# A change to a kernel

A Trainium2 kernel in Tile. Each change is traced through the code before it is run; then its result is given, and at the end why.

## The inputs

From the reference program:

~~~python
D_MODEL = 1024
BATCH = 1
SEQ = 512
DEPTH = 1
CHUNK = 64
MAX_STREAM_CHUNKS = 64
POOL_WINDOWS = (2, 4, 8, 16)
POOL_GROUPS = len(POOL_WINDOWS)
D_POOL = D_MODEL // 2
POOL_GW = D_POOL // POOL_GROUPS
D_CONV = D_MODEL // 2
CONV_WIDTH = 31
N_HEADS = 8
QK_NOPE = 64
QK_ROPE = 32
V_HEAD = 64
Q_LORA = 384
KV_LORA = 256
ROPE_THETA = 10000.0
Q_BLOCK = 128
N_BRANCH = 3
OFF_CONV = D_POOL
OFF_Q = OFF_CONV + 2 * D_CONV
OFF_KV = OFF_Q + Q_LORA
OFF_KR = OFF_KV + KV_LORA
OFF_GATE = OFF_KR + QK_ROPE
D_IN = OFF_GATE + N_BRANCH * D_MODEL
IN_SPLITS = (OFF_CONV, OFF_Q, OFF_KV, OFF_KR, OFF_GATE)
N_EXPERTS = 16
N_GROUPS = 4
EXPERTS_PER_GROUP = N_EXPERTS // N_GROUPS
TOPK_GROUPS = 1
TOP_K = 2
D_EXPERT = 512
MOE_BLOCK = 128
D_PLE = 256
DEEPNORM_ALPHA = (2 * DEPTH) ** 0.25
DEEPNORM_BETA = (8 * DEPTH) ** -0.25
LN_EPS = 1e-5
RMS_EPS = 1e-6
DEPTH_2 = 2
N_EVEN = (DEPTH_2 + 1) // 2
N_ODD = DEPTH_2 // 2
ALPHA = (2 * DEPTH_2) ** 0.25
BETA = (8 * DEPTH_2) ** -0.25
def setup_inputs(seed=0):
    out = dict(first_inputs(seed))
    for name, value in second_inputs(seed + 1).items():
        if name != "x":
            out[name + "_2"] = value
    return out
def setup_inputs(seed=0):
    import zlib
    import numpy as np
    out = dict(_drawn_inputs(seed))
    spreads = {}
    factors = {'conv_ln_b': 3.173,
     'q_norm_g': 5.097,
     'kv_norm_g': 4.255,
     'ssm_conv_b_2': 8.0,
     'ssm_d_2': 3.714,
     'ssm_norm_g_2': 8.0,
     'ffn_conv_b_2': 8.0}
    for name, (base, spread) in spreads.items():
        noise = np.random.default_rng([zlib.crc32(name.encode()), seed]).standard_normal(out[name].shape)
        drawn = base * np.exp(spread * noise) if base else spread * noise
        out[name] = jnp.asarray(drawn.astype(out[name].dtype))
    for name, factor in factors.items():
        out[name] = (out[name] * factor).astype(out[name].dtype)
    return out
~~~

## The kernel

This version passes the check below. Parts that the changes do not touch are left out, as marked.

~~~python
import heapq
from collections import deque
from contextlib import ExitStack
from itertools import chain, islice
import concourse.bass as bass
import concourse.tile as tile
from concourse import mybir
F32 = mybir.dt.float32
F32R = mybir.dt.float32r
BF16 = mybir.dt.bfloat16
I32 = mybir.dt.int32
AF = mybir.ActivationFunctionType
# ... lines 13 to 17 left out
S = 512
D = 1024
NT = S // P
# ... lines 21 to 38 left out
def drain(gen):
    for _ in gen:
        pass
class Prog:
    def __init__(self, ctx, tc, a, out):
# ... lines 44 to 55 left out
        self.put_off, self.busy, self.order = [], False, 0
# ... lines 57 to 67 left out
    def after(self, us, fn, key=None):
        heapq.heappush(self.put_off, (self.clock + us, self.order, fn, key))
        self.order += 1
    def step(self):
        _, _, fn, key = heapq.heappop(self.put_off)
# ... lines 73 to 76 left out
    def tick(self, us):
        self.clock += us
        if not self.busy:
            while self.spread and self.clock >= self.spread_at:
                self.spread_at = max(self.spread_at, self.clock - 2.0) + self.spread_gap
                self.spread.popleft()()
            while self.put_off and self.put_off[0][0] <= self.clock:
                self.step()
    def flush(self, key=None):
        while self.put_off and (key is None or any(p[3] == key for p in self.put_off)):
            self.step()
    def weave(self, main, fill, ratio):
        credit, t = 0.0, self.clock
        for _ in main:
            credit += (self.clock - t) * ratio
            while credit > 0.0:
# ... lines 93 to 97 left out
    def new_x(self):
        self.x = [self.f4(F32R, name="x") for _ in range(4)]
# ... lines 100 to 148 left out
    def split(self, hi, lo, src, scale=None):
# ... lines 150 to 182 left out
    def ahead(self, gen, n):
        q = deque()
        for x in gen:
            q.append(x)
            if len(q) > n:
                yield q.popleft()
        while q:
            yield q.popleft()
    def primed(self, gen, n):
# ... lines 192 to 195 left out
        yield from gen
# ... lines 197 to 222 left out
    def a_first(self, wts):
        ps = [self.psum() for _ in wts]
# ... lines 225 to 242 left out
    def b_tiles(self, w, col, n=512):
        ps = [self.psum()[:, :n] for _ in range(NT)]
# ... lines 245 to 250 left out
        for tt in range(NT):
# ... lines 252 to 289 left out
    def finish(self, w, korder, lhs, h, alpha, gb, post, scales=None):
# ... lines 291 to 293 left out
        st = [self.small([P, 2, 6], "fst", bufs=5) for _ in range(NT)]
# ... lines 295 to 298 left out
        for half in range(2):
            ko = korder[half]
            first, last = ko[0], ko[-1] + 1
            ps = [self.psum() for _ in range(NT)]
            n = len(ko) - (4 if half else 1)
            for _ in range(n):
# ... lines 305 to 308 left out
            ks = [x for _ in range(len(ko) - n) for x in next(seq)]
# ... lines 310 to 323 left out
    def ffn(self, l, h, post):
# ... lines 325 to 328 left out
        with self.tc.tile_pool(name=f"ffn{l}", bufs=1) as fp:
# ... lines 330 to 347 left out
            for i in range(NF):
                if i == 0:
                    first = deque(self.a_first([next(seq) for _ in range(4)]))
# ... lines 351 to 357 left out
                hid.append((hh, hl))
# ... lines 359 to 375 left out
    def thin(self, sp, w, then):
# ... lines 377 to 383 left out
        for k in range(KD):
            for i, x in enumerate(self.xk(k)):
# ... lines 386 to 397 left out
    def ssm(self, h, post):
# ... lines 399 to 402 left out
        with self.tc.tile_pool(name="ssm", bufs=1) as sp:
# ... lines 404 to 406 left out
            def steps(raw):
# ... lines 408 to 424 left out
                self.after(11.0, lambda: sums(dA.rearrange("p t h -> p (t h)")))
            def sums(dA):
# ... lines 427 to 447 left out
            xsf = [self.f4p.tile([P, 2, SSM_W], F32, name="xs", tag="f4") for _ in range(2)]
# ... lines 449 to 461 left out
            first = self.a_first([next(seq) for _ in range(4)])
# ... lines 463 to 541 left out
            ya = [self.f4(F32R, name="ya") for _ in range(4)]
            def shortconv():
                seq = self.a_seq([(w, o + i * P, KD, 1) for i in range(8) for o in (1024, 2048, 0)])
                for i in range(8):
                    ps = yield from self.a_gen(next(seq), self.xk, KD)
                    ch = T([P, S], "tmp", bufs=4)
                    nc.scalar.copy(ch, ps)
                    ps = yield from self.a_gen(next(seq), self.xk, KD)
# ... lines 550 to 552 left out
                    for tap, sh in ((1, 1), (0, 2)):
                        nc.vector.scalar_tensor_tensor(cc[:, sh:], ch[:, :S - sh], self.cv("scw", tap * 8 + i), cc[:, sh:],
                                                       op0=OP.mult, op1=OP.add)
                    ps = yield from self.a_gen(next(seq), self.xk, KD)
                    nc.vector.tensor_tensor(cc, cc, ps, op=OP.mult)
                    self.split(ya[i // 4][:, i % 4, :], ya[2 + i // 4][:, i % 4, :], cc)
            fill = shortconv()
            for _ in range(14):
                next(fill)
            self.flush()
            self.weave(scan(), fill, 3.2)
            drain(fill)
            def gated(tt, half, ps):
                th = T([P, S], "tmp", bufs=4)
                nc.scalar.activation(th, ps, AF.Tanh, scale=0.5)
                nc.vector.scalar_tensor_tensor(th, th, 1.0, ps, op0=OP.add, op1=OP.mult)
                xg = xs(tt)[:, half * 512:(half + 1) * 512]
                nc.vector.tensor_tensor(xg, xg, th, op=OP.mult)
                ssq = self.small([P, 1], "ssq")
                nc.scalar.activation(th, xg, AF.Square, scale=0.5, accum_out=ssq)
                nc.vector.tensor_scalar(ssq, ssq, 1.0 / 512.0, None, op0=OP.mult)
                rs = self.small([P, 1], "zrs")
                self.rsqrt(rs, ssq, LN_EPS)
                nc.vector.tensor_scalar(xg, xg, rs, 0.5, op0=OP.mult, op1=OP.mult)
            for tt, ps in enumerate(self.b_tiles(w, 3072)):
                gated(tt, 0, ps)
            for tt, ps in self.b_rows(w, 3072 + 512):
                gated(tt, 1, ps)
                self.after(6.0, lambda tt=tt: self.to_xT(xs(tt), tt))
            gb = self.ln_rows(a["ln_mix_g_2"][0], a["ln_mix_b_2"][0], sp, "bc")
            lhs = lambda k, sl: (ya[k // 4][:, k % 4, sl], ya[2 + k // 4][:, k % 4, sl]) if k < 8 else \
                self.xs(k - 8, sl)
            sc = lambda k: None if k < 8 else [self.cv("sng", k - 8 + q) for q in range(2)]
            k0, k1 = list(range(0, 8, 2)), list(range(8, 16, 2))
            fin = self.finish(wo, [k0 + k1, k1 + k0], lhs, h, ALPHA_2, gb, post, sc)
            for _ in range(16):
                next(fin)
            self.flush()
            drain(fin)
    def rope_tables(self, sp):
        nc = self.nc
        v = nc.vector
        tmp = sp.tile([P, S], F32, name="z", tag="z", bufs=2)
        pi = tmp[:, 192:192 + NT].bitcast(I32)
        nc.sync.dma_start(pi, self.a["positions"].rearrange("b (t p) -> p (b t)", p=P))
        pf = tmp[:, 200:200 + NT]
        v.tensor_copy(pf, pi)
        fr = tmp[:, 208:224]
        for j in range(16):
            nc.gpsimd.memset(fr[:, j:j + 1], ROPE_THETA ** (-2.0 * j / 32))
        SH = [P, NT, 16]
        ang, n, r = (tmp[:, i * 64:(i + 1) * 64].rearrange("p (t j) -> p t j", j=16) for i in range(3))
        v.tensor_tensor(ang, pf[:, :, None].to_broadcast(SH), fr[:, None, :].to_broadcast(SH), op=OP.mult)
        v.tensor_scalar(n, ang, 1.0 / TWO_PI, MAGIC, op0=OP.mult, op1=OP.add)
        v.tensor_scalar(n, n, MAGIC, None, op0=OP.subtract)
        v.scalar_tensor_tensor(r, n, -TP1, ang, op0=OP.mult, op1=OP.add)
        v.scalar_tensor_tensor(r, n, -TP2, r, op0=OP.mult, op1=OP.add)
        v.scalar_tensor_tensor(r, n, -TP3, r, op0=OP.mult, op1=OP.add)
        def wrap(x):
            v.tensor_scalar(n, x, PI_LO, -TWO_PI, op0=OP.is_gt, op1=OP.mult)
            v.tensor_tensor(x, x, n, op=OP.add)
            v.tensor_scalar(n, x, -PI_LO, TWO_PI, op0=OP.is_lt, op1=OP.mult)
            v.tensor_tensor(x, x, n, op=OP.add)
            v.tensor_scalar(x, x, PI_LO, -PI_LO, op0=OP.min, op1=OP.max)
        cs = sp.tile([P, NT, 2, 16], F32, name="cs")
        sn = sp.tile([P, NT, 2, 16], F32, name="sn")
        wrap(r)
        nc.scalar.activation(sn[:, :, 1, :], r, AF.Sin)
        v.tensor_scalar(sn[:, :, 0, :], sn[:, :, 1, :], -1.0, None, op0=OP.mult)
        v.tensor_scalar(r, r, TWO_PI / 4, None, op0=OP.add)
        wrap(r)
        nc.scalar.activation(cs[:, :, 0, :], r, AF.Sin)
        v.tensor_copy(cs[:, :, 1, :], cs[:, :, 0, :])
        return cs, sn
    def rope(self, sp, out, x, cs, sn, n):
        v = self.nc.vector
        xv = x.rearrange("p h (s j) -> p h s j", j=16)
        t = out.rearrange("p h (s j) -> p h s j", j=16)
        u = sp.tile([P, 4, 2, 16], F32, name="rpu", tag="rpu", bufs=1)[:, :n]
        v.tensor_tensor(t, xv, cs[:, None, :, :].to_broadcast([P, n, 2, 16]), op=OP.mult)
        for s in range(2):
            v.tensor_tensor(u[:, :, s, :], xv[:, :, 1 - s, :], sn[:, None, s, :].to_broadcast([P, n, 16]), op=OP.mult)
# ... lines 635 to 641 stand in the diff
            ps = self.psum()[:8, :P]
            self.tr(ps, sm, self.ident)
            r = sp.tile([P, S], F32, name="rsum", tag="rsum", bufs=1)
            t = r[0:8, 0:P]
            nc.scalar.copy(t, ps)
            d = self.dram.tile([2, S], F32, name=f"rows{self.pairs}")
            self.pairs += 1
            nc.gpsimd.dma_start(d.rearrange("j (t q) -> (j t) q", q=P), t)
            for j in range(2):
                nc.gpsimd.dma_start(r[j * 64:(j + 1) * 64, :], d[j:j + 1, :].to_broadcast([64, S]))
            return lambda: scale(pr, r)
        for i in range(n + 2):
# ... lines 654 to 660 stand in the diff
                nc.vector.tensor_reduce(mx, sc[:, :nk], axis=AX.X, op=OP.max, negate=True)
# ... lines 662 to 681 stand in the diff
    def mixer(self, x, h, post):
        nc, a, tc = self.nc, self.a, self.tc
        v = nc.vector
        w = a["w_in"][0]
        hd = self.dram.tile([S, D], F32, name="hin")
        with tc.tile_pool(name="mix", bufs=1) as sp:
            T = lambda shape, name, dt=F32, bufs=1: sp.tile(shape, dt, name=name, tag=name, bufs=bufs)
            tmp = lambda dt=F32: T([P, S], "tmp", dt, bufs=5)
            h0 = self.new_h()
            gb = self.f4p.tile([P, 2, D], F32, name="gb", tag="f4")
            for tt in range(NT):
                nc.sync.dma_start(h0[tt], x[tt * P:(tt + 1) * P, :])
                if tt < 2:
                    self.row(gb[:, tt, :], a[("ln_in_g", "ln_in_b")[tt]], D)
            for tt in range(NT):
                st = self.small([P, 2, 6], "fst", bufs=5)
                for q in range(2):
                    v.bn_stats(st[:, q, :], h0[tt][:, q * 512:(q + 1) * 512])
                self.ln_apply(h0[tt], st, gb)
                self.after(0.0, lambda tt=tt: self.to_xT(h0[tt], tt), ("x", tt))
            cqh, cql, ckv = self.f4(F32R, "cqh"), self.f4(F32R, "cql"), self.f4(F32R, "ckv")
            kr = T([P, NT, 32], "kr")
            def latent(ps, n, scale, hi, lo, tt, wait):
                t, u = tmp(), tmp()
                sq = self.small([P, 1], "lsq")
                nc.scalar.activation(t[:, :n], ps[:, :n], AF.Square, accum_out=sq)
                rs = self.small([P, 1], "lrs")
                v.tensor_scalar(sq, sq, 1.0 / n, None, op0=OP.mult)
                self.rsqrt(rs, sq, RMS_EPS)
                if scale != 1.0:
                    v.tensor_scalar(rs, rs, scale, None, op0=OP.mult)
                nc.scalar.activation(u[:, :n], ps[:, :n], AF.Copy, scale=rs)
                def turn():
                    pt = self.psum().rearrange("p (k c) -> p k c", c=P)
                    m = n // P
                    for k in range(m):
                        self.tr(pt[:, k, :], u[:, k * P:(k + 1) * P], self.ident)
                    sl = slice(tt * P, (tt + 1) * P)
                    self.split(hi[:, :m, sl], lo[:, :m, sl], pt[:, :m, :])
                self.after(wait, turn)
            for tt, ps in self.b_rows(w, 1536, 384):
                if tt == 0:
                    params = self.param_loads()
                latent(ps, 384, 96.0 ** -0.5, cqh, cql, tt, 5.0)
            for tt in range(NT):
                nc.sync.dma_start(hd[tt * P:(tt + 1) * P, :], h0[tt])
            self.param_columns(params)
            cs, sn = self.rope_tables(sp)
            for tt, ps in enumerate(self.b_tiles(w, 1920, 288)):
                self.rope(sp, kr[:, tt:tt + 1, :], ps[:, 256:288].rearrange("p (h j) -> p h j", h=1),
                          cs[:, tt], sn[:, tt], 1)
                latent(ps, 256, 1.0, ckv[:, 0:2], ckv[:, 2:4], tt, 4.0 + 2.5 * tt)
            self.ye = self.dram.tile([2 * S + CAP, D], F32, name="ye")
            z = tmp()
            nc.gpsimd.memset(z, 0.0)
            for half in range(2):
                nc.sync.dma_start(self.ye[:2 * S, half * 512:(half + 1) * 512].rearrange("(a p) c -> p a c", p=P),
                                  z[:, None, :].to_broadcast([P, 2 * NT, 512]))
            oa = self.f4(F32, "oa")
            def heads_weights(g):
                wq = self.b_chunk(a["w_uq"][0], 0, g * 384, [self.cv("qng", k) for k in range(2)], n=384)
                wq += self.b_chunk(a["w_uq"][0], 2, g * 384, [self.cv("qng", 2)], n=384, kt=1)
                return wq, self.b_chunk(a["w_ukv"][0], 0, g * 512, [self.cv("kng", k) for k in range(2)])
            def project(wq, wk):
                qT, kT = T([P, 4, S], "qT"), T([P, 4, S], "kT")
                vt = T([P, NT, 2, 256], "vt", F32R)
                def turn(src, dst, sl):
                    pt = self.psum().rearrange("p (k c) -> p k c", c=P)
                    for j in range(4):
                        self.tr(pt[:96, j, :], src[:, j, :], self.ident)
                    nc.scalar.copy(dst[:96, :, sl], pt[:96])
                for tt in range(NT):
                    sl = slice(tt * P, (tt + 1) * P)
                    pq, pk = self.psum()[:, :384], self.psum()
                    for k, wh, wl in wq:
                        self.mm3(pq, cqh[:, k, sl], cql[:, k, sl], wh, wl, k == 0, k == 2)
                    for k, wh, wl in wk:
                        self.mm3(pk, ckv[:, k, sl], ckv[:, 2 + k, sl], wh, wl, k == 0, k == 1)
                    pq = pq.rearrange("p (h j) -> p h j", j=96)
                    pk = pk.rearrange("p (h j) -> p h j", j=128)
                    qt, kt = T([P, 4, 96], "qt", bufs=2), T([P, 4, 96], "kt", bufs=2)
                    nc.scalar.copy(qt[:, :, 0:64], pq[:, :, 0:64])
                    self.rope(sp, qt[:, :, 64:96], pq[:, :, 64:96], cs[:, tt], sn[:, tt], 4)
                    nc.scalar.copy(kt[:, :, 0:64], pk[:, :, 0:64])
                    nc.gpsimd.tensor_copy(kt[:, :, 64:96], kr[:, tt:tt + 1, :].to_broadcast([P, 4, 32]))
                    y, x = vt[:, tt], pk.rearrange("p (n j) c -> p n j c", j=2)[:, :, :, 64:128]
                    nc.scalar.copy(y[:, :, 64:192].rearrange("p n (j c) -> p n j c", c=64), x)
                    for j in range(2):
                        v.tensor_tensor(y[:, :, 192 * j:192 * j + 64], x[:, :, j, :],
                                        y[:, :, 64 + 64 * j:128 + 64 * j].bitcast(F32), op=OP.subtract)
                    self.after(2.0, lambda qt=qt, sl=sl: turn(qt, qT, sl))
                    self.after(2.0, lambda kt=kt, sl=sl: turn(kt, kT, sl))
                return qT, kT, vt
            def heads(g, qT, kT, vt):
                def scores(j, tt):
                    nk = (tt + 1) * P
                    sc = self.psum()
                    self.mm(sc[:, :nk], qT[:96, j, tt * P:(tt + 1) * P], kT[:96, j, :nk], start=True, stop=False)
                    self.mm(sc[:, nk - P:nk], self.identb, self.chunkm, start=False, stop=True)
                    return sc
                def keys_down(pt, tt):
                    n, d = min(tt + 1, 2), 256 if tt == NT - 1 else 0
                    c = tt * P - d
                    self.split(*(t[:, c:c + 384 * n].rearrange("p (k c) -> p k c", c=384)[:, :, d:d + P] for t in pa),
                               pt[:, :n, :])
                    if tt >= 2:
                        c = (tt - 2) * P
                        self.split(*(pb[:, o + c:o + c + (tt - 1) * P].rearrange("p (k c) -> p k c", c=P) for o in (0, 512)),
                                   pt[:, 2:tt + 1, :])
# ... lines 791 to 798 stand in the diff
                    o = oa[j * 64:(j + 1) * 64, 2 * g + n, :]
                    nc.scalar.copy(o, po[(1 - j) * 64:(2 - j) * 64, :])
                    v.tensor_tensor(o, o, po[j * 64:(j + 1) * 64, :], op=OP.add)
                def scale(n, r):
                    o = oa[:, 2 * g + n, :]
                    v.tensor_tensor(o, o, r, op=OP.mult)
                return self.attend(sp, range(4), scores, keys_down, mix, scale)
            acc = [self.hp.tile([P, 2, S], F32, name="macc", tag="h")]
            pa = [self.hp.tile([P, D], F32R, name="pta", tag="h") for _ in range(2)]
            pb = self.hp.tile([P, D], F32R, name="ptb", tag="h")
            am = lambda m: acc[m // 2][:, m % 2, :]
            conv = []
            self.spread_gap = 2.2
            def gate(b, m, wt, out):
                ps = yield from self.a_gen(wt, self.xk, KD)
                nc.scalar.activation(out, ps, AF.Tanh, scale=0.5, bias=self.bg[:, b * 8 + m:b * 8 + m + 1])
            def branch(b, xh, xl, proj, ms=range(8)):
                seq = self.a_seq([it for m in ms for it in [(w, 2208 + b * D + m * P, KD, 1), (proj, m * P, 4, 1)]])
                for m in ms:
                    t = tmp()
                    yield from gate(b, m, next(seq), t)
                    ps = yield from self.a_gen(next(seq), lambda k: (xh[:, k, :], xl[:, k, :]), 4)
                    if b == 0:
                        v.scalar_tensor_tensor(am(m), t, 1.0, ps, op0=OP.add, op1=OP.mult)
                    else:
                        v.scalar_tensor_tensor(t, t, 1.0, ps, op0=OP.add, op1=OP.mult)
                        nc.gpsimd.tensor_tensor(am(m), am(m), t, op=OP.add)
                    yield
            def channels(c):
                seq = self.a_seq([(w, o + c * P, KD, 1) for o in (512, 1024)])
                pa = yield from self.a_gen(next(seq), self.xk, KD)
                pg = yield from self.a_gen(next(seq), self.xk, KD)
                z = T([P, S], "z", bufs=2)
                nc.scalar.activation(z, pg, AF.Tanh, scale=0.5)
                v.scalar_tensor_tensor(z, z, 1.0, pa, op0=OP.add, op1=OP.mult)
                ca = T([P, S], "cacc", bufs=4)
                nc.scalar.activation(ca, z, AF.Copy, scale=self.cv("cw", 30 * 4 + c))
                conv.append(ca)
                def tap(k):
                    sh = 30 - k
                    return lambda: v.scalar_tensor_tensor(ca[:, sh:], z[:, :S - sh], self.cv("cw", k * 4 + c), ca[:, sh:],
                                                          op0=OP.mult, op1=OP.add)
                self.spread.extend(tap(k) for k in range(29, -1, -1))
                self.spread.append(lambda: nc.scalar.activation(ca, ca, AF.Identity, scale=0.5, bias=self.cv("cb", c)))
            def pooled(g, seq, pwh, pwl, poh, pol):
                pu = yield from self.a_gen(next(seq), self.xk, KD)
                u = tmp()
                nc.scalar.copy(u, pu)
                cur = u
                for st in range(g + 1):
                    sh = 1 << st
                    nx = tmp()
                    nc.gpsimd.tensor_copy(nx[:, :sh], cur[:, :sh])
                    nc.gpsimd.tensor_tensor(nx[:, sh:], cur[:, sh:], cur[:, :S - sh], op=OP.add)
                    cur = nx
                win = 2 << g
                e = self.small([P, 16], "pe")
                v.tensor_tensor(e[:, :win], cur[:, :win], self.inv16[:, :win], op=OP.mult)
                v.tensor_tensor(e[:, :win], e[:, :win], u[:, :win], op=OP.subtract)
                v.scalar_tensor_tensor(u, cur, 1.0 / win, u, op0=OP.mult, op1=OP.subtract)
                v.tensor_copy(u[:, :win], e[:, :win])
                uh, ul = tmp(F32R), tmp(F32R)
                self.split(uh, ul, u)
                def project():
                    ps = self.psum()
                    self.mm3(ps, pwh[:, g, :], pwl[:, g, :], uh, ul, True, True)
                    self.split(poh[:, g, :], pol[:, g, :], ps, scale=self.cv("psc", g))
                self.after(5.0 + 2.0 * g, project, "pool")
            def pools():
                pwh, pwl = self.wsplit(self.raw(a["pool_w"][0].rearrange("g c d -> (g c) d"), 4, P))
                seq = self.a_seq([(w, 0, KD, 4)], 1)
                for g in range(4):
                    yield from pooled(g, seq, pwh, pwl, poh, pol)
            first = channels(0)
            next(first)
            weights = [heads_weights(0)]
            drain(first)
            self.flush()
            poh, pol = self.f4(F32R, "poh"), self.f4(F32R, "pol")
            def more():
                weights.append(heads_weights(1))
                yield
            fills = [chain(channels(1), pools(), more()),
                     chain(channels(2), channels(3), branch(0, poh, pol, a["pool_proj"][0], range(2)))]
            for g in range(2):
                qkv = project(*weights[g])
                self.flush("pool")
                self.weave(heads(g, *qkv), fills[g], 1.9)
                drain(fills[g])
            acc += [self.hp.tile([P, 2, S], F32, name="macc", tag="h") for _ in range(3)]
# ... lines 889 to 905 left out
            def turn_back(t, sl):
                if not pn:
                    pn.extend(self.psum() for _ in range(4))
# ... lines 909 to 918 left out
            while self.spread:
# ... lines 920 to 940 left out
            for tt in range(NT):
                nc.sync.dma_start(h[tt], hd[tt * P:(tt + 1) * P, :])
            ko = list(range(0, KD, 2))
            emb, at = self.embed(), len(ko) * NT
            for i, _ in enumerate(self.finish(a["w_out"][0], [ko, ko], self.xs, h, ALPHA_1, gb, post)):
                if i == NT or i >= at:
                    next(emb)
    def fox(self, h, post):
# ... lines 949 to 951 left out
        with self.tc.tile_pool(name="fox", bufs=1) as sp:
# ... lines 953 to 955 left out
            vs = [self.f4p.tile([P, 8, 256], F32R, name="v", tag="f4") for _ in range(NT)]
# ... lines 957 to 964 left out
            def steps(raw):
                x = T(HV, "fx")
                nc.vector.tensor_tensor(x, raw, self.rows16["bf"][:, None, :].to_broadcast(HV), op=OP.add)
                m = T(HV, "fm")
                nc.vector.scalar_tensor_tensor(m, x, -1.0, x, op0=OP.mult, op1=OP.min)
                e = T(HV, "fe")
                nc.scalar.activation(e, m, AF.Exp)
                self.log1p(sp, m, e, HV)
                lf = T(HV, "lf")
                nc.vector.scalar_tensor_tensor(lf, x, 0.0, m, op0=OP.min, op1=OP.subtract)
                self.after(7.0, lambda: sums(lf))
            def sums(lf):
                pc = self.psum()[:, :64].rearrange("p (t h) -> p t h", h=16)
                self.mm(pc, self.upper, lf, start=True, stop=False)
                for c in range(NT - 1):
                    self.mm(pc[:, c + 1:, :], self.ones, lf[:, c:c + 1, :].to_broadcast([P, NT - 1 - c, 16]),
                                     start=False, stop=c == NT - 2)
                hi = T(HV, "cumh", F32R)
                nc.scalar.copy(hi, pc)
                nc.vector.tensor_tensor(cum[:, :, 16:32], pc, hi.bitcast(F32), op=OP.subtract)
                nc.vector.tensor_copy(cum[:, :, 0:16], hi.bitcast(F32))
                self.after(1.5, turn_sums)
            def turn_sums():
                pr = self.psum()[:32, :]
                for c in range(NT):
                    self.tr(pr[:, c * P:(c + 1) * P], cum[:, c, :], self.ident)
                nc.scalar.copy(cp, pr)
                nc.scalar.mul(cn, pr, -1.0)
            fl = T(HV, "fl")
            for tt, ps in self.b_rows(w, 2048 + 768, 272):
                values(tt, 768, ps[:, :256])
                nc.vector.tensor_copy(fl[:, tt, :], ps[:, 256:])
            steps(fl)
            for c in (0, 384):
                for tt, ps in enumerate(self.b_tiles(w, 2048 + c, 384)):
                    values(tt, c, ps)
            self.flush()
            of = [self.f4(name="of") for _ in range(2)]
            seq = self.a_seq([(w, o + i * P, KD, 1) for i in range(8) for o in (0, 1024)])
            part = {(nm, i, j): (T([P, S], f"{nm}1{i}{j}", F32R), T([P, S], f"{nm}2{i}{j}", F32R))
                    for nm in "qk" for i in range(2) for j in range(2)}
            for i in range(2):
                for j in range(2):
                    nc.scalar.copy(part["q", i, j][1][64:96, :], cp)
                    nc.scalar.copy(part["k", i, j][1][96:, :], cn)
            made = [0, 0]
            def qk(n):
                for nm in "qk":
                    ps = yield from self.a_gen(next(seq), self.xk, KD)
                    while made[1] < 8 * (n - 1):
                        yield True
                    for j in range(2):
                        src = ps[j * 64:(j + 1) * 64, :]
                        t1, t2 = part[nm, n % 2, j]
                        hd = self.sel2[:, 2 * n + j:2 * n + j + 1].to_broadcast([32, S])
                        if nm == "q":
                            self.split(t1[0:64, :], t1[64:, :], src, scale=0.125)
                            nc.gpsimd.tensor_copy(t2[0:64, :], t1[0:64, :])
                            nc.gpsimd.tensor_copy(t2[96:, :], hd)
                        else:
                            self.split(t1[0:64, :], t2[0:64, :], src)
                            nc.gpsimd.tensor_copy(t1[64:, :], t1[0:64, :])
                            nc.gpsimd.tensor_copy(t2[64:96, :], hd)
                    made[0] = n if nm == "k" else n - 1
                    yield
            ph, pl = T([P, 1664], "ph", F32R), T([P, 1664], "pl", F32R)
            def block(t, tt):
                d = 256 if tt == NT - 1 else 0
                c = tt * P - d
                return t[:, c:c + 384 * (tt + 1)].rearrange("p (k c) -> p k c", c=384)[:, :, d:d + P]
            def scores(hd, tt):
                nk = (tt + 1) * P
                sc = self.psum()
                for i in range(2):
                    q, k = (part[nm, hd // 2 % 2, hd % 2][i] for nm in "qk")
                    self.mm(sc[:, :nk], q[:, tt * P:(tt + 1) * P], k[:, :nk], start=i == 0, stop=False)
                self.mm(sc[:, nk - P:nk], self.identb, self.causal, start=False, stop=True)
                return sc
            def keys_down(pt, tt):
                self.split(block(ph, tt), block(pl, tt), pt[:, :tt + 1, :])
# ... lines 1045 to 1052 stand in the diff
                nc.scalar.copy(o, po[(1 - j) * 64:(2 - j) * 64, :])
                nc.vector.tensor_tensor(o, o, po[j * 64:(j + 1) * 64, :], op=OP.add)
            def scale(n, r):
                o = of[n // 4][:, n % 4, :]
                nc.vector.tensor_tensor(o, o, r, op=OP.mult)
            def turn(i):
                self.split(*self.xk(i), of[i // 4][:, i % 4, :])
            def fill():
# ... lines 1061 to 1072 stand in the diff
            drain(qk(0))
            rest = fill()
            for _ in range(6):
                next(rest)
            due = self.clock
            for i, _ in enumerate(self.attend(sp, range(16), scores, keys_down, mix, scale)):
                due = max(due + 2.15, self.clock)
                made[1] = i + 1
                while self.clock < due or made[0] < min(7, (i + 3) // 8):
                    if next(rest, True):
                        break
            gb.append(self.ln_rows(a["ln_mix_g_2"][1], a["ln_mix_b_2"][1]))
            drain(rest)
            turn(7)
            drain(fin)
    def moe(self, h, post):
        nc, a, tc = self.nc, self.a, self.tc
        v = nc.vector
        up, down = a["exp_w_up"][0], a["exp_w_down"][0]
        h1 = self.dram.tile([S, D], F32, name="h1")
        ye = self.ye
        with tc.tile_pool(name="moe", bufs=1) as sp:
            T = lambda shape, name, dt=F32, bufs=1: sp.tile(shape, dt, name=name, tag=name, bufs=bufs)
            E = [P, NT, 16]
            G = [P, NT * 4, 4]
            bc = lambda t, n: t[:, :, None].to_broadcast([P, t.shape[1], n])
            strict = T([P, P], "strict")
            v.tensor_tensor(strict, self.upper, self.ident, op=OP.subtract)
            def count(shape, name, pattern, base=0, mult=0):
                t = T(shape, name)
                nc.gpsimd.iota(t, pattern=pattern, base=base, channel_multiplier=mult, allow_small_or_imprecise_dtypes=True)
                return t
            down16 = count([P, 16], "down16", [[-1, 16]], 16)
            io = count([P, 16], "io16", [[1, 16]])
            tok = count([P, NT], "tok", [[P, NT]], 0, 1)
            iop = count([P, P], "iop", [[1, P]])
            both, pos, aff = T(E, "both"), T(E, "pos"), T(E, "aff")
            tab = T([CAP, 16], "tab", I32)
            sw = T([CAP, 16], "sw")
            spare = count([P, 1], "spare", [[0, 1]], 2 * S, 1)
            spare1 = count([P, 1], "spare1", [[0, 1]], 2 * S + 1, 1)
            tok2 = [tok, count([P, NT], "tok2", [[P, NT]], S, 1)]
            to = T([CAP, 16], "to", I32)
            ni, ctli = T([P, 1], "ni", I32), T([P, NOV], "ctli", I32)
            oh, pj, rh = [], [], []
            wt, oslot, orows, tables = [], [], [], []
            ready = []
            def first_max(x, n, m, nm):
                mx, ix, oh = T([P, m], nm + "m"), T([P, m], nm + "i"), T([P, m, n], nm + "o")
                v.tensor_reduce(mx, x, axis=AX.X, op=OP.max)
                v.tensor_tensor(oh, x, bc(mx, n), op=OP.is_equal)
                v.tensor_tensor(oh, oh, down16[:, None, 16 - n:].to_broadcast([P, m, n]), op=OP.mult)
                v.tensor_reduce(ix, oh, axis=AX.X, op=OP.max)
                v.tensor_tensor(oh, down16[:, None, 16 - n:].to_broadcast([P, m, n]), bc(ix, n), op=OP.is_equal)
                return mx, oh
            def pick(nm, o, x):
                t, r = T(E, "pick"), T([P, NT], nm)
                v.tensor_tensor(t, o, x, op=OP.mult)
                v.tensor_reduce(r, t, axis=AX.X, op=OP.add)
                return r
            def choose(raw):
                nc.scalar.activation(aff, raw, AF.Tanh, scale=0.5)
                v.tensor_scalar(aff, aff, 0.5, 0.5, op0=OP.mult, op1=OP.add)
                sel = T(E, "sel")
                v.tensor_tensor(sel, aff, self.rows16["rb"][:, None, :].to_broadcast(E), op=OP.add)
                selg = sel.rearrange("p t (g j) -> p (t g) j", j=4)
                m1, o1 = first_max(selg, 4, 16, "fa")
                rest = T(G, "rest")
                v.scalar_tensor_tensor(rest, o1, NEG, selg, op0=OP.mult, op1=OP.add)
                m2, o2 = first_max(rest, 4, 16, "fb")
                v.tensor_tensor(m1, m1, m2, op=OP.add)
                _, og = first_max(m1.rearrange("p (t g) -> p t g", g=4), 4, NT, "fc")
                keep = og.rearrange("p t g -> p (t g)")
                for o in (o1, o2):
                    v.tensor_tensor(o, o, bc(keep, 4), op=OP.mult)
                    oh.append(o.rearrange("p (t g) j -> p t (g j)", g=4))
                v.tensor_tensor(both, oh[0], oh[1], op=OP.add)
                self.after(5.0, place, "place")
                wt.extend(pick(f"w{j}", oh[j], aff) for j in range(2))
                ws = T([P, NT], "ws")
                v.tensor_tensor(ws, wt[0], wt[1], op=OP.add)
                v.reciprocal(ws, ws)
                for j in range(2):
                    v.tensor_tensor(wt[j], wt[j], ws, op=OP.mult)
                    r = T([P, NT, 48], f"rh{j}")
                    v.tensor_tensor(r[:, :, 0:16], oh[j], tok[:, :, None].to_broadcast(E), op=OP.mult)
                    v.tensor_tensor(r[:, :, 16:32], oh[j], tok2[j][:, :, None].to_broadcast(E), op=OP.mult)
                    v.tensor_tensor(r[:, :, 32:48], oh[j], wt[j][:, :, None].to_broadcast(E), op=OP.mult)
                    rh.append(r)
            def place():
# ... lines 1163 to 1185 left out
                for j in range(2):
                    for tt in range(NT):
                        lh = T([P, CAP], "tlh", bufs=8)
                        v.tensor_scalar(lh, iop[:, :CAP], pj[j][:, tt:tt + 1], None, op0=OP.is_equal)
                        lhs.append((lh, rh[j][:, tt, :]))
                self.after(3.0, lambda: tokens(lhs, free), "tokens")
                tables.append(lambda: slots(nov))
            def tokens(lhs, free):
                tp = self.psum()[:CAP, :48]
                for i, (lh, r) in enumerate(lhs):
# ... lines 1196 to 1201 left out
            def slots(nov):
# ... lines 1203 to 1220 left out
                for j in range(2):
# ... lines 1222 to 1229 left out
                    oslot.append(t)
# ... lines 1231 to 1234 left out
                    orows.append(r)
# ... lines 1236 to 1243 left out
            def fetch(n):
                chunks.extend(islice(load, n))
            def wrows():
                while chunks:
# ... lines 1248 to 1272 left out
            def product(x, n):
                ps = [self.psum() for _ in range(2)]
                for _ in range(n):
# ... lines 1276 to 1302 left out
            late = gb = None
            xs = dict(enumerate(ready))
            hid = None
            for e in range(NE + 1):
                if e < NE:
                    self.flush(("g", e))
                    th = glu(product(xs.pop(e), KD))
                    if e + 2 < NE:
                        xs[e + 2] = gather(e + 2)
                if e:
                    self.flush(("t", e - 1))
                    py = product(hid, 4)
                    if e == NE - 1:
                        late = self.ple_late_weights()
# ... lines 1317 to 1325 left out
            add = list(self.ple_late(sp, h, late))
            tags = ["xg", "xg", "yt", "yt", "xo"]
            y = []
            for i in range(2 * NT):
                r, tag = i % 2 * S + i // 2 * P, tags[i % 5]
                y.append(sp.tile([P, D], F32, name="yb", tag=tag, bufs=1 if tag == "xo" else 2))
# ... lines 1332 to 1343 left out
    def extra(self, T, h1, up, down, ni, tables, ctli, oslot, rows, iop, spare, glu):
# ... lines 1345 to 1347 left out
        def turned(x, dst, m):
            for j in range(0, m, 4):
                ps = self.psum().rearrange("p (k c) -> p k c", c=P)
                for i in range(4):
                    self.tr(ps[:, i, :CAP], x[:, (j + i) * P:(j + i + 1) * P], self.ident[:CAP, :CAP])
                v.tensor_copy(dst[:, j:j + 4, :], ps[:, :, :CAP])
        def product(w, ex, m, xt):
            ps = [self.psum() for _ in range(2)]
# ... lines 1356 to 1361 left out
        with tc.If(n > 0):
            tables()
            with tc.For_i(0, n):
# ... lines 1365 to 1384 left out
                turned(xg, xt, KD)
# ... lines 1386 to 1388 left out
                turned(th, ht, 4)
# ... lines 1390 to 1400 left out
    def embed(self):
# ... lines 1402 to 1416 left out
        self.pe = [self.f4(name="pe") for _ in range(2)]
        yield
        for tt in range(NT):
# ... lines 1420 to 1430 left out
        nc.scalar.activation(th, pg, AF.Tanh, scale=0.5)
# ... lines 1432 to 1434 left out
        for tt, pg in self.b_rows(self.a["ple_gate"][0], 0):
            self.ple_add(sp, self.pe[0][:, tt, :], pg, h[tt][:, :512])
            yield tt
    def ple_late_weights(self):
        hi, lo = ([self.f4(F32R, name=nm) for _ in range(2)] for nm in ("pgh", "pgl"))
# ... lines 1440 to 1445 left out
        for tt in range(NT):
# ... lines 1447 to 1449 left out
    def wsplit_scaled(self, v, scales):
# ... lines 1451 to 1456 left out
        for i, s in enumerate(scales):
# ... lines 1458 to 1462 left out
        nc.scalar.activation(t, ps, AF.Identity, scale=self.cv("xw", 36 + i), bias=self.cv("xb", i))
# ... lines 1464 to 1467 left out
        nc.scalar.activation(th, t, AF.Tanh, scale=0.5)
        nc.vector.scalar_tensor_tensor(t, th, 1.0, t, op0=OP.add, op1=OP.mult)
        return t
    def param_loads(self):
        a, nc = self.a, self.nc
        lst = [("cw", a["conv_dw"][0])]
        for key, nm in (("cb", "conv_b"), ("clg", "conv_ln_g"), ("clb", "conv_ln_b"), ("psc", "pool_scale"),
                        ("qng", "q_norm_g"), ("kng", "kv_norm_g"), ("bg", "b_gate"), ("scw", "sc_conv_w_2"),
                        ("xw", "ssm_conv_w_2"), ("xb", "ssm_conv_b_2"), ("sng", "ssm_norm_g_2")):
            lst.append((key, a[nm][0]))
# ... lines 1478 to 1481 left out
        for key, ap in lst:
# ... lines 1483 to 1486 left out
            while done < n:
                used = (pos + done) % P
                m = min(n - done, P - used)
                if used == 0:
                    i = len(parts)
                    parts.append(stage[:, i // 4, i % 4 * P:(i % 4 + 1) * P])
# ... lines 1493 to 1501 left out
        return pos, [(t, min(P, pos - i * P)) for i, t in enumerate(parts)]
# ... lines 1503 to 1510 left out
    def new_h(self):
        return [self.hp.tile([P, D], F32, name="h", tag="h") for _ in range(NT)]
def program(ctx, tc, a, out, phases=("mix", "moe", "ssm", "ffn0", "fox", "ffn1"), hin=None):
# ... lines 1514 to 1519 left out
        for tt in range(NT):
# ... lines 1521 to 1523 left out
    for i, ph in enumerate(phases):
# ... lines 1525 to 1528 left out
        if ph == "mix":
            k.mixer(a["x"][0], h, post)
        elif ph == "moe":
            k.moe(h, post)
        elif ph == "ssm":
            k.ssm(h, post)
        elif ph == "fox":
            k.fox(h, post)
        else:
            k.ffn(int(ph[3]), h, post)
# ... lines 1539 to 1545 left out
def kernel(**inputs):
# ... lines 1547 to 1549 left out
    from concourse.bass_utils import run_bass_kernel_spmd as _run
# ... lines 1551 to 1562 left out
~~~

## The check

Each version is built for the chip and then run in the instruction-level simulator with its race detector on. The run must end, and the outputs must be finite and agree with the reference within bounds. A version can fail by a data race, a semaphore race, a deadlock, NaN or inf, wrong values, a read of memory that it has not written, or a refusal by the build. The simulator fills memory that was never written with NaN and refuses most reads of bytes that still belong to an earlier tile. Tile gives a tile its slot at its first write; tiles of one tag take their slots in the order in which the code first writes them, while other ready work may be reordered; a deadlock over slots is found when the kernel is built. The race detector takes semaphore waits and drains, with what follows from them, as order. Queue order serves between TensorE's matmuls and transposes, except in the row-tile case below; on another engine it does not order a compute instruction's write after an earlier compute instruction's read, whatever the distance. It also counts as data races, when nothing orders them, two engines on one PSUM bank and 32-partition quadrant, reads included; two matmuls from different row tiles of one tiling mode into one bank and quadrant; and two Pool instructions in which different Q7 cores both read or both write the same 16 partitions, the cores being counted from each operand's start partition. A wait on an engine's compute instruction covers its earlier compute instructions. Most reads of SBUF or PSUM bytes last written under another tensor's name are refused, padding included.

## Change 1, to the kernel above

~~~diff
--- before.py
+++ after.py
@@ -635,7 +635,7 @@
         v.tensor_tensor(t, t, u, op=OP.add)
     def attend(self, sp, heads, scores, keys_down, mix, scale):
         nc = self.nc
-        units = [(hd, tt) for hd in heads for tt in range(NT)]
+        units = [(hd, tt) for hd in heads for tt in reversed(range(NT))]
         live, late, n = {}, deque(), len(units)
         def turned(pr, sm):
             nc.vector.reciprocal(sm, sm)
@@ -654,7 +654,7 @@
             if i < n:
                 hd, tt = units[i]
                 nk = (tt + 1) * P
-                if hd % 2 == 0 and tt == 0:
+                if hd % 2 == 0 and tt == NT - 1:
                     sums = sp.tile([P, 8], F32, name="asum", tag="asum", bufs=2)
                 sc = scores(hd, tt)
                 mx = self.small([P, 1], "smx")
@@ -662,20 +662,21 @@
                 p = live[i] = sp.tile([P, S], F32, name="pr", tag="pr", bufs=2)
                 j = hd % 2 * NT + tt
                 nc.scalar.activation(p[:, :nk], sc[:, :nk], AF.Exp, bias=mx, accum_out=sums[:, j:j + 1])
-                if j == 7:
-                    live["s"] = hd // 2, sums
+                if j == NT:
+                    live["s"] = sums
             while late and late[0][0] <= i:
                 late.popleft()[1]()
-            if i >= 2 and units[i - 2][1] == NT - 1:
+            if i >= 2 and units[i - 2][1] == 0:
                 mix(units[i - 2][0])
-                if units[i - 2][0] % 2:
-                    late.append((i + 4, turned(*live.pop("s"))))
             if 1 <= i < n + 1:
                 p, tt = live.pop(i - 1), units[i - 1][1]
                 pt = self.psum().rearrange("p (k q) -> p k q", q=P)
                 for k in range(tt + 1):
                     self.tr(pt[:, k, :], p[:, k * P:(k + 1) * P], self.ident)
                 keys_down(pt, tt)
+                hd = units[i - 1][0]
+                if hd % 2 and tt == 0:
+                    late.append((i + 7, turned(hd // 2, live.pop("s"))))
             yield
         for _, fn in late:
             fn()
@@ -791,8 +792,8 @@
                 def mix(j):
                     n, j = j // 2, j % 2
                     po = self.psum()
-                    for k in range(NT):
-                        for i in range(2):
+                    for i in range(2):
+                        for k in range(NT):
                             x = pa[i][:, 512 * k:384 * k + 512] if k < 2 else pb[:, 512 * i + 256 * (k - 2):][:, :512 - k * P]
                             self.mm(po[:, k * P:], vt[:, k, n, j * P:(j + 1) * P], x,
                                     start=k == 0 and i == 0, stop=k == NT - 1 and i == 1)
@@ -1045,8 +1046,8 @@
             def mix(hd):
                 n, j = hd // 2, hd % 2
                 po = self.psum()
-                for k in range(NT):
-                    for x in (ph, pl):
+                for x in (ph, pl):
+                    for k in range(NT):
                         self.mm(po[:, k * P:], vs[k][:, n, j * P:(j + 1) * P], x[:, 512 * k:384 * k + 512],
                                 start=k == 0 and x is ph, stop=k == NT - 1 and x is pl)
                 o = of[n // 4][j * 64:(j + 1) * 64, n % 4, :]
@@ -1061,12 +1062,13 @@
                 for n in range(1, 8):
                     yield from qk(n)
                 for q in range(7):
-                    while made[1] < 8 * q + 14:
+                    while made[1] < 8 * q + 17:
                         yield True
                     turn(q)
                     yield
-                    if q % 2:
+                    if q in (1, 3):
                         yield from islice(fin, NT)
+                yield from islice(fin, NT)
             gb = []
             ko = list(range(0, KD, 2))
             fin = self.finish(wo, [ko, ko], self.xs, h, ALPHA_2, lambda: gb[0], post)
~~~

### Trace

1. The diff, hunk by hunk.
 - `units`: the `tt` order becomes 3, 2, 1, 0 for each head.
 - The `asum` tile (bufs=2) is now made at `tt == NT - 1`.
 - `live["s"]` is now set at `j == NT` and holds only `sums`.
 - `mix` now triggers on `units[i - 2][1] == 0`. `turned` moves after `keys_down`, with its entry due at `i + 7`; this touches tags `asum` and `rsum` (bufs=1) and one PSUM tile.
 - Both `mix` bodies swap their loops: hi/lo part outside, k inside. The moving operands are `pa`, `pb`, `ph`, `pl`, and the output is one PSUM bank `po`.
 - In fox `fill`, the threshold goes from 8q+14 to 8q+17, and the third `islice(fin, NT)` moves from q=5 to after q=6.

2. Is `sums` complete and the right tile when it is read? For pair 0 the units are u=0..3 = (0,3),(0,2),(0,1),(0,0) and u=4..7 = (1,3),(1,2),(1,1),(1,0). With `j = hd % 2 * NT + tt` the columns written are 3,2,1,0,7,6,5,4. `j == NT` means hd odd and tt=0, which is u=7, the last of the pair. So `live["s"] = sums` is set after all eight accumulations have been emitted. At i=8 the new pair rebinds `sums`, but `live["s"]` still holds the old tile. In that same trip `hd, tt` = (1,0) passes `if hd % 2 and tt == 0`, and `live.pop("s")` returns pair 0's tile. Every column of `[P, 8]` is written before `nc.vector.reciprocal(sm, sm)`. For the last pair u=n-1, the pop happens at i=n, inside `1 <= i < n + 1`. The suspicion closes.

3. Does `asum` with two slots suffice? Pair 0's tile is last read at i=8 by the transpose `self.tr(ps, sm, self.ident)`. Pair 1's first write is at i=8 and takes slot two. Pair 2's is at i=16 and needs pair 0's slot, whose readers were all emitted by i=8. No cycle arises.

4. Does the column-to-query mapping survive? `d.rearrange("j (t q) -> (j t) q", q=P)` takes row j*4+t from column j*4+t of `sums`, and the columns are still indexed by `tt` itself, not by visit order. Row j of `d` is therefore still in token order.

5. Could `scale` run before `mix`, or on the wrong `rsum`? `turned` is called at i=u+1, so the entry is due at u+8. `mix` of the odd head is emitted at u+2. At trip u+8, `late.popleft()[1]()` multiplies `o` by `r`, six trips after `mix`. The next pair's `turned` is at (u+8)+1 = u+9, so the only `rsum` slot has had its last reader emitted one trip before its next first write. For mixer, n=16: pair 0 scales at i=15 and pair 1's `turned` comes at i=16. Pair 1's entry is due at 23, beyond the last trip 17, so `for _, fn in late: fn()` runs it after `mix` at i=17. For fox the last pair has u=63, `turned` at 64, `mix` at 65, and the tail runs the scale. All ordered.

6. Do `pa`, `pb`, `ph`, `pl` hold one head when `mix` reads them? At trip u+2 with units[u]=(hd,0), the body calls `mix(hd)` first and only then `keys_down` of units[u+1]=(hd+1,3). Head hd's last `keys_down` was at u+1. So the program order is full head, read, overwrite, and Tile turns the overwrite into a wait on TensorE's reads.

7. Is everything that `mix` reads written? In mixer, tt=3 gives c=128, d=256, columns 384..512 and 768..896; tt=2 gives 256..384 and 640..768; tt=1 gives 128..256 and 512..640; tt=0 gives 0..128. Reads are 0:512 for k=0 and 512:896 for k=1. In `pb`, tt=2 writes 0..128 and tt=3 writes 128..384, at offsets 0 and 512; reads are 0:256 and 256:384 at those offsets. In fox, k=3 reads 1536:1664, which tt=3 writes (128+1152+256=1536). Reversing the order changes none of these addresses.

8. Does the swapped loop break accumulation? First trip: k=0 with i=0 (or `ph`), `start=True`, output `po[:, 0:]`, 512 columns, a whole bank. The Trainium skill's PSUM page says that such a first matmul clears the bank's bits and overwrites, and that later ones add where the bit is set. The next are k=1,2,3 of the high part into `po[:, 128:]`, `[256:]`, `[384:]`, all adding. The low part then begins at k=0 with start False. The last is k=3, i=1 (or `pl`), where stop is true. It is the same set of products with one start, and no other group opens in that bank between them. The values differ only in fp32 summation order.

9. Are `p` and `sc` narrow reads safe with the wide unit first? `p[:, :nk]` is written from `sc[:, :nk]`, and the transposes take k up to `tt`, exactly nk columns. `pr` has two slots; unit i is read at i+1 and its slot is reused at i+2. A stale tail is never read.

10. Fox: can `turn(q)` precede `scale(q)`? Pair q has u=8q+7, so scale is at i=8q+15, after which `made[1]` is 8q+16. The guard asks for 8q+17, one trip later. For q=6 it asks 65, and the last trip i=65 sets `made[1]` to 66, so `drain(rest)` cannot spin for ever. `qk(n)` waits for 8(n-1) emitted units; pair n-2's units still occupy 8(n-2)..8(n-1)-1, so the two-way `part` buffers remain protected. The loop's need of (i+3)//8 pairs is first m at i=8m-3, when `made[1]` is 8m-2, past qk(m)'s gate of 8(m-1).

11. Does `fin` see turned rows? `ko` is 0,2,4,6, each covering two k tiles. Half 0 does n=4-1=3 steps of NT yields before its tail, as far as the printed lines show. Steps come after q=1 (tiles 0,1), q=3 (tiles 2,3), and now q=6 (tiles 4,5 turned by q=5). Twelve yields in total are unchanged, and `turn(7)` precedes `drain(fin)`. `turn` overwrites `xk` only after all `qk` have finished, because `fill` runs them first.

12. PSUM slots: `finish` keeps four tiles open, and `turned` now takes its tile after `pt` instead of before it. The count of `psum` slots is in unprinted lines. Each of `sc`, `po`, `pt` and `ps` in `attend` has its reader emitted soon after its writer, so none of these four waits on a reader written later than the next request among them. `gb` can now be allocated before the third `fin` step; later `fin` steps already followed it, and its slot depends on no unemitted reader that is visible.

13. Weighing: the riskiest new access is the scale of `of` against `turn(q)` and the reuse of `rsum`. The guard `made[1] < 8 * q + 17` and the u+8 / u+9 spacing close both. Only the unprinted slot counts remain open. The forecast is a pass.

Verdict before the run: it passes the check (chance of passing: 91 in 100).

### Result

The version read memory that it had not written, or went out of bounds.

~~~text
RuntimeError: Attempt to read data for sbuf tensor qT_886 (id: 176) accessed memory that's uninitialized
~~~

## Trying a fix

The message says that a read of `qT` met bytes never written; it gives no offset. `project` does not write `qT` and `kT` itself: each `tt` puts off two `turn` calls with `self.after(2.0, ...)`, which only `tick` or `flush` runs. At g=0 `self.flush("pool")` pops nothing, since `pools()` sits in the fill not yet started. The old first unit (0,0) read slice 0, put off three iterations earlier. With `reversed(range(NT))` the first unit (0,3) reads `qT[:96, 0, 384:512]` and `kT[:96, 0, :512]`, so the last `turn` calls, still queued, are needed at once. The repair must emit all eight before `heads` starts; a full flush there covers both tensors and both g. Fox flushes before its attention and drains `qk(0)`, so needs nothing.

~~~diff
--- before.py
+++ after.py
@@ -884,5 +884,5 @@
             for g in range(2):
                 qkv = project(*weights[g])
-                self.flush("pool")
+                self.flush()
                 self.weave(heads(g, *qkv), fills[g], 1.9)
                 drain(fills[g])
~~~

A full flush runs every queued `turn`, so all four slices of `qT` and `kT` have their writers before the first `scores`, and the pool projections still run. Each `turn` takes one PSUM tile and emits its reader directly, so no slot is held. The remaining risk is a second fault hidden in fox: the third `fin` step can now follow the allocation of `gb`, and its slot counts rest on lines left out. That seems unlikely to fail. Chance of passing: 88 in 100.

The patched version passed the check.

The run confirms the cause. The full flush cures the fault; it was not run on a chip. "must emit all eight before `heads` starts" is too strong: the first `scores` reads `qT` slice 3 and all of `kT`, five of the turns. The queue runs its calls in due order and the turn of `kT` slice 3 is the last of the eight, so a flush that reaches it runs the other three too. `self.flush()` at the end of `project`, after its loop, would serve too. The reversed order stays.

## Why change 1 failed

A read waits only for writes that were issued before it. That follows from the code and the message: no write of those bytes precedes the matmul in issue order, so nothing holds it back. Before the change, at g=0, only the clock estimate protected these reads, by releasing each slice ahead of its unit. A chip would be harmed too: leftover bytes would enter the scores.

The trace in hindsight. No step visited the operands of the mixer's `scores`. Step 9 asked whether `p` and `sc` are safe "with the wide unit first" but looked only downstream of the matmul. Step 7 checked the columns that `mix` reads. Step 10 followed fox's q/k production and its gates, but the mixer's producer was not opened. It was assumed that `project(*weights[g])` leaves `qT` and `kT` filled, although the two `self.after(2.0, ...)` calls were in print.

Step 13's "Only the unprinted slot counts remain open" was therefore false. The recounts in steps 2, 5, 7 and 10 hold, and the patched version keeps the orders that they checked.

To carry over. When a change alters the order in which a loop consumes slices, find each slice's producer and check that it is issued before the first trip that reads the slice in the new order, especially when production is deferred by a clock and the flush between is keyed.
